# A change to a kernel

A Trainium2 kernel in raw Bass. Each change is traced through the code before it is run; then its result is given, and at the end why.

## The inputs

From the reference program:

~~~python
D_MODEL = 1024
BATCH = 1
SEQ = 256
DEPTH = 2
HEAD_DIM = 64
N_HEADS = 4
MIX_WIDTH = N_HEADS * HEAD_DIM
N_BRANCH = 4
NORM_EPS = 1e-6
MASK_VALUE = -1e30
SB_QBLOCK = 128
RWKV_DECAY_LORA = 64
RWKV_AAA_LORA = 64
RWKV_MV_LORA = 32
RWKV_GATE_LORA = 128
RWKV_GN_EPS = 64e-5
MOBA_BLOCK = 256
MOBA_TOPK = 3
MOBA_QCHUNK = 32
ROPE_THETA = 500000.0
ROPE_DIM = HEAD_DIM // 4
HGRN_CHUNK = 16
D_FF = -(-(8 * D_MODEL) // (3 * 256)) * 256
SB_COLS = 3 * MIX_WIDTH
RWKV_COLS = 3 * MIX_WIDTH + RWKV_DECAY_LORA + RWKV_AAA_LORA + RWKV_GATE_LORA
MOBA_COLS = 3 * MIX_WIDTH
HGRN_COLS = 4 * MIX_WIDTH
SB_OFF = 0
RWKV_OFF = SB_OFF + SB_COLS
MOBA_OFF = RWKV_OFF + RWKV_COLS
HGRN_OFF = MOBA_OFF + MOBA_COLS
GATE_OFF = HGRN_OFF + HGRN_COLS
IN_COLS = GATE_OFF + N_BRANCH * D_MODEL
DEPTH_2 = 1
GRID_W = 64
CTX_LEN = 256
MLA_HEADS = 8
QK_NOPE = 128
QK_ROPE = 64
V_DIM = 128
Q_LORA = 384
KV_LORA = 256
ROPE_BASE = 10000.0
ROPE_PAIRS = QK_ROPE // 4
Q_BLOCK = 128
ML_HEADS = 4
def setup_inputs(seed=0):
    out = dict(first_inputs(seed))
    for name, value in second_inputs(seed + 1).items():
        if name != "x":
            out[name + "_2"] = value
    return out
def setup_inputs(seed=0):
    import zlib
    import numpy as np
    out = dict(_drawn_inputs(seed))
    spreads = {}
    factors = {'rwkv_k_k': 5.491,
     'rwkv_gn_w': 5.96,
     'rwkv_gn_b': 6.034,
     'rwkv_v0': 5.82,
     'hgrn_gn_g': 6.109,
     'final_g': 2.674,
     'ctx_2': 3.308,
     'b_mod_2': 3.99,
     'norm1_2': 8.0,
     'q_norm_2': 8.0,
     'w_uq_2': 3.894,
     'kv_norm_2': 8.0,
     'conv_b_2': 8.0,
     'ml_norm_2': 8.0,
     'ml_skip_2': 8.0,
     'norm2_2': 8.0,
     'final_norm_2': 2.803}
    for name, (base, spread) in spreads.items():
        noise = np.random.default_rng([zlib.crc32(name.encode()), seed]).standard_normal(out[name].shape)
        drawn = base * np.exp(spread * noise) if base else spread * noise
        out[name] = jnp.asarray(drawn.astype(out[name].dtype))
    for name, factor in factors.items():
        out[name] = (out[name] * factor).astype(out[name].dtype)
    return out
~~~

## The kernel

This version passes the check below. Parts that the changes do not touch are left out, as marked.

~~~python
from contextlib import ExitStack
import numpy as np
import concourse.bass as bass
from concourse import mybir
ALU = mybir.AluOpType
ACT = mybir.ActivationFunctionType
F32 = mybir.dt.float32
I32 = mybir.dt.int32
U32 = mybir.dt.uint32
AX = mybir.AxisListType.X
L = 2
DFF = 2816
# ... lines 13 to 20 left out
NSLOT = 3
# ... lines 22 to 24 left out
def constants():
# ... lines 26 to 53 left out
    ch = np.arange(128) % 64
# ... lines 55 to 82 left out
    misc = np.zeros((128, 32), np.float32)
# ... lines 84 to 101 left out
        arrays.append(np.ascontiguousarray(np.concatenate([parts[k] for k in names], 1)))
# ... lines 103 to 121 left out
class Line:
# ... lines 123 to 129 left out
    def mark(self, *names):
        for name in names:
            assert not self.final or self.table[name] == (self.sem, self.n), name
            self.table[name] = (self.sem, self.n)
    def wait_ge(self, *names):
        for name in names:
            if name is None or (not self.final and name not in self.table):
                continue
            self.wait_at(*self.table[name])
# ... lines 139 to 145 left out
    def tt(self, out, x, y, op):
        self.own()
        return self.e.tensor_tensor(out, x, y, op)
    def ts(self, out, x, s1, op0, s2=None, op1=None):
        self.own()
        if s2 is None:
            return self.e.tensor_scalar(out, x, s1, None, op0)
        return self.e.tensor_scalar(out, x, s1, s2, op0, op1)
    def stt(self, out, x, s, y, op0, op1):
        self.own()
        return self.e.scalar_tensor_tensor(out=out, in0=x, scalar=s, in1=y, op0=op0, op1=op1)
# ... lines 157 to 159 left out
    def recip(self, out, x):
        self.own()
        return self.e.reciprocal(out, x)
# ... lines 163 to 168 left out
    def act(self, out, x, f, scale=1.0, bias=None, accum=None):
        self.own()
        kw = {}
        if bias is not None:
            kw["bias"] = bias
        if accum is not None:
            kw["accum_out"] = accum
        return self.e.activation(out, x, f, scale=scale, **kw)
# ... lines 177 to 185 left out
    def then_inc(self, sem, n):
        return self
class Counter:
    def wait_ge(self, sem, value):
        return Counted()
    def matmul(self, *a, **k):
        return Counted()
# ... lines 193 to 213 left out
        for _ in range(n):
# ... lines 215 to 218 left out
def build(nc, a, outs, coff, ooff, ocols):
    with ExitStack() as ctx:
# ... lines 221 to 224 left out
        s_slot = [sem(f"s_slot{i}_landed") for i in range(NSLOT + MORE + LOWER)]
# ... lines 226 to 235 left out
        banks = [ctx.enter_context(nc.psum_tensor(f"ps{i}", [128, 512], F32)) for i in range(8)]
# ... lines 237 to 278 left out
        misc = lambda i: c("misc")[:, i:i + 1]
        flat = lambda z: z.rearrange("p a b -> p (a b)")
# ... lines 281 to 324 left out
        mark = place["top"]
# ... lines 326 to 356 left out
        R.S = alloc(2, 2, 64)
# ... lines 358 to 455 left out
        E = Space()
        E.h2 = alloc(8, 256)
        E.h2t = halves(flat(E.h2))
        E.xs = alloc(8, 128)
        E.sq = flat(E.xs).rearrange("p (a n) -> p a n", a=4)
        E.lg = alloc(2, 16)
        E.rsc = alloc(2)
        E.aff = alloc(2, 16)
        E.rs = alloc(2, 3)
        E.sr = alloc(2, 4)
        E.gg = alloc(8)
        assert place["top"] <= LOW - LOWER * SLOT
        place["top"] = LOW
        E.bi = alloc(2, 512)
        E.Sm = alloc(2, 512)
        E.hid = alloc(2, 512)
        assert place["top"] <= ARENA - MORE * SLOT
        crow = flat(cc)
        top16 = flat(E.hid)
        E.at = halves(top16[:, 0:512])
        E.mx, E.ixu, E.ixf = (top16[:, 512 + 32 * i:544 + 32 * i] for i in range(3))
        E.SG = halves(low[:, top_2 - 256:top_2 + 768])
# ... lines 478 to 484 stand in the diff
        ps = lambda name: banks[bank_of.get(name, 0)][:, :]
        wslot = lambda name: slots[slot_of.get(name, 0)]
        IN1 = [("hq", 2560, 512, "cccc"), ("hg", 3072, 512, "01cc"), ("sq", 0, 512, "cccc"), ("sv", 512, 256, "01"),
               ("mq", 1792, 512, "cccc"), ("mv", 2304, 256, "01")]
        gate_col = lambda n, ch: 3584 + 1024 * n + 512 * ch
        at_ = lambda hd, t: 4 * (hd % 2) + 2 * (hd // 2) + t
# ... lines 491 to 502 left out
        FJOBS += [("d", (half, kc), k0) for half in range(2) for kc in range(3) for k0 in range(0, 8 if kc < 2 else 6, 4)]
# ... lines 504 to 509 left out
        TJOBS = []
        for nm, c0, w, N in IN2:
# ... lines 512 to 520 left out
        V_ORDER = [1, 0, 3, 2]
# ... lines 522 to 530 left out
        def sync_program(S):
            turn = {"n": 0}
            held, landed = {}, {}
            def load(name, *pieces, at=None):
# ... lines 535 to 538 left out
                S.wait_ge(held.get(i))
                for view, src in pieces:
                    S.e.dma_start(view(slots[i]), src).then_inc(s_slot[i], 16)
# ... lines 542 to 545 left out
            def columns(name, view, k, c0, w):
                load(name, (lambda t: t[:, 0:k * w], view[:, k * c0:k * (c0 + w)]))
# ... lines 548 to 568 left out
            S.e.dma_start(col[:, :], a["cols"]).then_inc(s_first, 16)
            S.e.dma_start(flat(x), a["x"]).then_inc(s_first, 16)
            for l in range(L):
                for c0, w in RP_LOADS:
                    columns(f"{l}w{c0}", a["w_in"][l], 8, c0, w)
                    if l == 0 and c0 == RP_LOADS[0][0]:
                        S.e.dma_start(cst0[:, :], a["cst0"]).then_inc(s_cst0, 16)
                if l == 0:
                    S.e.dma_start(early, a["early"]).then_inc(s_par, 16)
                    S.e.dma_start(late, a["late"]).then_inc(s_par, 16)
# ... lines 579 to 585 left out
                for _ in mods:
# ... lines 587 to 589 left out
                for half in range(2):
                    columns(f"{l}o{half}", a["w_out"][l], 8, 512 * half, 512)
                for j in FJOBS:
                    if j[0] == "f" and j[2] == 0:
                        load(fname(l, j), (lambda t: t, a["w_ffn_up"][l, j[1]]))
                    if j[0] == "d" and j[2] == 0:
                        half, kc = j[1]
                        nk = 8 if kc < 2 else 6
                        load(fname(l, j), (lambda t: t[:, 0:nk * 512],
                                           a["w_ffn_down"][l, half, :, 4096 * kc:4096 * kc + 512 * nk]))
            for nm, c0, w, N in IN2:
                for s0 in range(0, w, 512):
                    columns(f"t{nm}{s0}", a["w_in_2"], 8, c0 + s0, min(512, w - s0))
            for ch in range(2):
                columns(f"uq{ch}", a["w_uq_2"], 3, 768 * ch, 768)
            load("qkblk", (lambda t: t[:, 0:2048], a["qk_blocks"]))
            for ch in range(2):
# ... lines 607 to 628 stand in the diff
            turn = {"m": 0, "p": 0, "f": 0, "w": 0}
            pool = {"m": [0, 1, 2, 3, 4], "p": [5, 6, 7], "f": list(range(8)), "w": list(range(8))}
            freed = {}
            ident, ones = c("ident"), c("ones")
            def take_bank(i, made, release):
                PE.wait_ge(freed.get(i))
                bank_of[made] = i
                freed[i] = release
                return banks[i]
            def take(kind, made, release):
                which = pool[kind]
                turn[kind] += 1
                return take_bank(which[(turn[kind] - 1) % len(which)], made, release)
# ... lines 642 to 652 left out
            def units(l, nm, c0, w, parts):
                wt = halves(wslot(f"{l}w{c0}")[:, 0:8 * w], 8)
# ... lines 655 to 677 left out
            def modulation(l):
                PE.wait_ge("cc")
                for g3 in MOD_PARTS[l]:
                    b = take_bank(5, f"mod{g3}.ps", f"mod{g3}.row")
                    for kq in range(4):
# ... lines 683 to 688 left out
                        ins.then_inc(*PE(f"mod{g3}{kq}.used"))
# ... lines 690 to 697 left out
            def rwkv(l):
# ... lines 699 to 728 left out
                one(b[:, :], c("blk"), flat(R.t1)).then_inc(*PE(f"{l}kn.ps"))
# ... lines 730 to 732 left out
                one(b[:, :], c("blk"), flat(R.t1)).then_inc(*PE(f"{l}bo.ps"))
# ... lines 734 to 791 left out
                for t in range(2):
                    if t:
                        PE.wait_ge(f"{l}S")
# ... lines 795 to 821 left out
                    if t == 0:
# ... lines 823 to 828 left out
                        ins.then_inc(*PE(f"{l}S.ps"))
# ... lines 830 to 837 left out
            def stick(l):
# ... lines 839 to 841 left out
                for pr in range(2):
                    hds = (2 * pr, 2 * pr + 1)
                    bs = {hd: take("m", f"{l}sz{hd}.ps", f"{l}lk{hd}") for hd in hds}
                    for hd in hds:
                        one(bs[hd][:, 0:256], kh(hd)[:, 0:128], qh(hd))
                    for hd in hds:
                        one(bs[hd][:, 256:384], kh(hd)[:, 128:256], qh(hd)[:, 128:256]).then_inc(*PE(f"{l}sz{hd}.ps"))
# ... lines 849 to 852 left out
                for pr in range(2):
                    hds = (2 * pr, 2 * pr + 1)
                    bs = {hd: take("m", f"{l}sa{hd}.ps", f"{l}sa{hd}") for hd in hds}
# ... lines 856 to 878 left out
            def moba(l):
# ... lines 880 to 887 left out
                for pr in range(2):
                    hds = (2 * pr, 2 * pr + 1)
                    PE.wait_ge(f"{l}mqk")
                    bs = {hd: take("m", f"{l}ms{hd}.ps", f"{l}mp{hd}") for hd in hds}
# ... lines 892 to 895 left out
                    for hd in hds:
                        PE.e.matmul(bs[hd][:, 0:128], ident, ng, start=False, stop=False)
                        PE.e.matmul(bs[hd][:, 256:384], ident, ng, start=False, stop=True).then_inc(*PE(f"{l}ms{hd}.ps"))
# ... lines 899 to 915 left out
            def hgrn(l):
                bs = [take("m", f"{l}hs{n}.ps", f"{l}hs{n}") for n in range(2)]
# ... lines 918 to 925 left out
                for lev in range(8):
                    bs = [take("m", f"{l}hl{lev}{n}.ps", f"{l}hl{lev}{n}") for n in range(2)]
# ... lines 928 to 974 left out
            def ffn(l):
                turn["f"], turn["m"] = 0, 4
                for m, j in enumerate(FJOBS):
# ... lines 978 to 997 left out
                    else:
                        half, kc = j[1]
                        k0 = 8 * kc + j[2]
                        if k0 == 0:
                            bs = [take_bank(4 * half + i, f"{l}dn{half}{i}.ps", f"{l}x{4 * half + i}") for i in range(4)]
                        for i in range(4):
# ... lines 1004 to 1009 left out
                            if k0 + kn == 22:
                                ins.then_inc(*PE(f"{l}dn{half}{i}.ps"))
# ... lines 1012 to 1014 left out
            for l in range(L):
                pool["m"], pool["p"] = [0, 1, 2, 3, 4], [5, 6, 7]
                rw = rwkv(l)
                for n, i in enumerate(RP):
                    c0, w = next(z for z in RP_LOADS if z[0] <= 768 + 128 * i)
                    ld = f"{l}w{c0}"
# ... lines 1021 to 1025 left out
                    PE.wait_ge(ld)
# ... lines 1027 to 1053 left out
                for half in range(2):
                    w = halves(wslot(f"{l}o{half}")[:, 0:4096], 8)
                    for m in range(4):
                        i = 4 * half + m
                        PE.wait_ge(f"{l}o{half}")
# ... lines 1059 to 1066 left out
            def columns_of(m, part):
                nm, ld, z, o, n, N, end = TJOBS[m]
# ... lines 1069 to 1118 left out
            for j in range(2):
                PE.wait_ge(f"qp{2 * j + 1}0")
                b = take("m", f"qr{j}.ps", f"qr{j}")
                one(b[:, :], c("arot"), flat(T.qpe[:, 2 * j:2 * j + 2, :])).then_inc(*PE(f"qr{j}.ps"))
# ... lines 1123 to 1173 left out
            def stats():
# ... lines 1175 to 1202 left out
                for y, nm, read in ((1, "bf", "lg"), (0, "bi", "gr")):
                    b = take_bank(7, f"{nm}.ps", read)
                    for d in range(2):
                        order = [0, 1, 2, 3] if d == 0 else V_ORDER
# ... lines 1207 to 1225 left out
                one(b[:, 0:32], c("flip"), flat(T.XT[:, 1, :, :])).then_inc(*PE("gn.ps"))
# ... lines 1227 to 1286 left out
            PE.wait_ge("to0")
            bs = [take_bank(i, f"tx{i}.ps", f"x2{i}") for i in range(4)]
# ... lines 1289 to 1297 left out
            PE.wait_ge("to1")
# ... lines 1299 to 1323 left out
            for hh in range(2):
                for t in range(2):
                    b = take_bank(2 * t + hh, f"h2{t}{hh}.ps", f"h2{t}{hh}")
                    transposes([(b[:, 128 * i:128 * i + 128], E.h2[:, 4 * hh + i, 128 * t:128 * t + 128])
                                for i in range(4)]).then_inc(*PE(f"h2{t}{hh}.ps"))
# ... lines 1329 to 1356 left out
            def residual(t, hh):
                for i in range(4):
                    PE.e.matmul(banks[4 + 2 * t + hh][:, 128 * i:128 * i + 128], x[:, 4 * hh + i, 128 * t:128 * t + 128],
# ... lines 1360 to 1365 left out
            between = {(0, "gate", i): (lambda i=i: first_tokens(i + 2)) for i in range(6)}
            between[0, "gate", 6] = slots_of_tokens
            for z in range(2):
                between[0, "up", 4 + z] = lambda z=z: turned_weights(z)
                between[0, "up", 6 + z] = lambda z=z: row("g2b", 6 + z, z, lambda i: mod[:, 40 + i, 0:1])
                for g_ in range(3):
                    between[g_, "down", z] = lambda g_=g_, z=z: tokens_of(g_ + 1, z)
                between[3, "down", z] = lambda z=z: row("fb", z, z, lambda i: pc("final_norm_2", i))
                for t in range(2):
                    between[1, "gate", 1 + 2 * t + z] = lambda t=t, z=z: residual(t, z)
            def stream(g_, nm, lhs, bs):
                for k in range(8):
                    w = wslot(f"e{g_}{nm}{k}").rearrange("p (e n) -> p e n", e=4)
                    PE.wait_ge(f"e{g_}{nm}{k}", f"xs0{k}" if (g_, nm) == (0, "gate") else None)
                    for ch in range(2):
                        for e_ in range(4):
                            ins = PE.e.matmul(bs[ch][32 * e_:32 * e_ + 32, :], lhs(k, e_),
                                              w[:, e_, 512 * ch:512 * ch + 512], start=k == 0, stop=k == 7)
                    ins.then_inc(*PE(f"e{g_}{nm}{k}.used"))
                    if (g_, nm, k) in between:
# ... lines 1386 to 1399 stand in the diff
                mine = lambda k, e_: E.xs[:, k, 32 * e_:32 * e_ + 32]
                if g_:
                    PE.wait_ge(f"xg{g_}1")
                bs = [take_bank(ch, f"eg{g_}{ch}.ps", f"eg{g_}{ch}") for ch in range(2)]
                stream(g_, "gate", mine, bs)
                bs = [take_bank(2 + ch, f"eu{g_}{ch}.ps", f"eu{g_}{ch}") for ch in range(2)]
                stream(g_, "up", mine, bs)
                PE.wait_ge(f"eu{g_}1")
                for ch in range(2):
                    b = take_bank(ch, f"et{g_}{ch}.ps", f"et{g_}{ch}")
                    transposes([(b[:, 128 * i:128 * i + 128], E.hid[:, ch, 128 * i:128 * i + 128])
# ... lines 1411 to 1418 stand in the diff
                return A.act(out, z, Copy)
            def squares(name, sq, src, D):
                A.act(sq, src, ACT.Square, scale=float(D) ** -0.5).then_inc(*A(f"{name}.sq"))
            def inverse_root(name, rs, eps=misc(1)):
                A.wait_ge(f"{name}.ss")
                A.act(rs, ps(f"{name}.ss")[:, 0:rs.shape[1]], Ln, bias=eps).then_inc(*A(f"{name}.ln"))
                A.act(rs, rs, Exp, scale=-0.5).then_inc(*A(f"{name}.rs"))
            def evict(l, nm, i, out, f=Copy, scale=1.0, bias=None, name=None):
                A.wait_ge(f"{l}{nm}{i}.ps")
                A.act(out, ps(f"{l}{nm}{i}.ps")[:, 0:256], f, scale=scale, bias=bias).then_inc(
# ... lines 1429 to 1473 left out
            def rwkv(l):
# ... lines 1475 to 1479 left out
                for i in range(2):
                    A.act(R.av[:, i, :], ps(f"{l}av.ps")[:, 256 * i:256 * i + 256], Tanh, scale=0.5,
                          bias=ha0[:, l, i:i + 1]).then_inc(*A())
# ... lines 1483 to 1489 left out
                if l:
                    yield
                    A.wait_ge(f"{l}vg.ps")
                    for i in range(2):
                        A.act(R.vg[:, i, :], ps(f"{l}vg.ps")[:, 256 * i:256 * i + 256], Tanh, scale=0.5,
                              bias=hv0[:, i:i + 1]).then_inc(*A())
# ... lines 1496 to 1520 left out
                A.act(R.st[:, 1, :], R.st[:, 1, :], Ln, scale=1.0 / 64, bias=misc(2)).then_inc(*A())
# ... lines 1522 to 1524 left out
            def stick(l):
# ... lines 1526 to 1531 left out
                A.act(K.az, K.az, Ln, bias=misc(0)).then_inc(*A(f"{l}az"))
# ... lines 1533 to 1555 left out
            def hgrn(l):
                yield from none(9)
                A.wait_ge(f"{l}hvar")
                A.act(H.st[:, 1, :], H.st[:, 1, :], Ln, scale=1.0 / 64, bias=misc(1)).then_inc(*A())
# ... lines 1560 to 1562 left out
            def split(l, m):
                j = FJOBS[m]
                A.wait_ge(fname(l, j), f"{l}s{m - 3}.used" if m > 2 else None)
                high_part(f"{l}sh{m}", F.buf[m % 3][:, 0, 0:fwidth(j)],
                          wslot(fname(l, j))[:, foff(j):foff(j) + fwidth(j)])
            def split2(m):
                nm, ld, z, o, n, N, end = TJOBS[m]
                A.wait_ge(ld, tused(m - 3))
                high_part(f"tsh{m}", tbuf(m)[:, 0, 0:8 * n], wslot(ld)[:, 2048 * z:2048 * z + 8 * n])
            def context(m):
# ... lines 1573 to 1577 left out
                if 26 <= m < 30:
                    for i in (2 * m - 52, 2 * m - 51):
                        A.wait_ge(f"cn.t{i}")
                        A.act(fr(T.hc[:, 0, 0, i, :]), T.ymla[:, i, :], ACT.Identity, bias=mod[:, i, 1:2]).then_inc(
# ... lines 1582 to 1604 left out
            def begin(l, i, name):
                A.wait_ge(name)
                A.act(B.xg[:, i, :], x[:, i, :], Copy, scale=pc(("norm1_g", l), i)).then_inc(*A(f"{l}xg{i}"))
                A.act(B.gates[:, i, :], x[:, i, :], ACT.Square, scale=1.0 / 32).then_inc(*A())
            A.wait_at(s_first, 32)
            for l in range(L):
                if l == 0:
                    for i in range(4, 8):
                        A.act(B.xg[:, i, :], x[:, i, :], Copy, scale=pc(("norm1_g", 0), i)).then_inc(*A(f"0xg{i}"))
# ... lines 1614 to 1630 left out
                if l == 1:
                    A.e.dma_start(flat(T.ctxT), a["ctx"]).then_inc(s_ctx, 16)
# ... lines 1633 to 1636 left out
                for i in range(8):
                    A.wait_ge(f"{l}xo{i}")
                    A.act(fr(F.hh[:, i, :]), x[:, i, :], Copy, scale=pc(("norm2_g", l), i)).then_inc(*A(f"{l}n2.hi{i}"))
# ... lines 1640 to 1652 left out
            for i in range(8):
                A.wait_ge(f"ln.t{i}")
                A.act(fr(T.hc[:, 1, 0, i, :]), T.ymla[:, i, :], ACT.Identity, bias=mod[:, i, 0:1]).then_inc(*A())
                A.act(T.hx[:, i, :], T.ymla[:, i, :], ACT.Identity, bias=mod[:, i, 0:1]).then_inc(*A(f"hx{i}"))
            inverse_root("fin", T.rs1)
            def xm_out(lo):
                for i in (lo, lo + 1):
                    A.wait_ge(f"xm{i}.ps", "gate_rows.used")
# ... lines 1661 to 1685 left out
            for h in range(2):
                A.wait_ge(f"qk{h}.ps")
                A.act(T.qk[:, 4 * h:4 * h + 4, :], v4(ps(f"qk{h}.ps")), Copy, scale=1.0 / 16).then_inc(*A(f"qk{h}"))
# ... lines 1689 to 1732 left out
            def stats():
# ... lines 1734 to 1738 left out
                A.act(s0, s0, Ln, bias=misc(0)[0:64]).then_inc(*A("lsig"))
# ... lines 1740 to 1754 left out
            for i in range(8):
                A.act(T.xs[:, i, :], T.xc[:, i, 256:512], Copy, scale=pc("ml_skip_2", i)).then_inc(*A(f"xs_{i}"))
# ... lines 1757 to 1761 left out
            def cell(d, q):
                for hd in (q, q + 2):
# ... lines 1764 to 1768 left out
                    for s4 in range(4):
                        A.act(T.AE[d, q][:, s4, :], ps(f"mb{d}{hd}.ps")[:, 0:256], ACT.Relu,
                              bias=stat(d, "g", s4)[:, hd:hd + 1]).then_inc(*A())
# ... lines 1772 to 1783 left out
            A.act(T.ss, T.ss, Ln, scale=1.0 / 256, bias=misc(1)).then_inc(*A())
# ... lines 1785 to 1792 left out
            for i in range(8):
                A.wait_ge(f"x2{i}", "gg")
                A.act(E.h2[:, i, :], x[:, i, :], Copy, scale=E.gg[:, i:i + 1]).then_inc(*A(f"z{i}.x"))
            A.wait_ge("tok.ss")
            A.act(E.rsc, ps("tok.ss")[:, 0:2], ACT.Sqrt, scale=1.0 / 1024, bias=misc(1)).then_inc(*A("tok.sqrt"))
# ... lines 1798 to 1800 left out
            for t in range(2):
                for hh in range(2):
                    A.wait_ge("h210.ps" if (t, hh) == (0, 0) else "h201.ps" if t == 0 else "h211.ps")
                    A.act(E.h2t[:, t, 512 * hh:512 * hh + 512], ps(f"h2{t}{hh}.ps"), Copy,
                          scale=E.rsc[:, t:t + 1]).then_inc(*A(f"h2{t}{hh}"))
            def slots_out(i, z):
                return A.act(E.xs[:, i, :], z, ACT.Identity, bias=mod[:, 24 + i, 0:1])
# ... lines 1808 to 1810 left out
            for g_ in range(4):
                A.wait_ge(f"e{g_}gate7.used", "bi2")
                for ch in range(2):
                    A.act(E.hid[:, ch, :], ps(f"eg{g_}{ch}.ps"), ACT.Silu).then_inc(*A(f"eg{g_}{ch}"))
# ... lines 1815 to 1821 left out
                for h in range(2):
                    if g_ < 3:
                        A.wait_ge(f"xg{g_ + 1}{h}.ps")
                        for i in range(4):
                            ins = slots_out(4 * h + i, ps(f"xg{g_ + 1}{h}.ps")[:, 128 * i:128 * i + 128])
                            ins.then_inc(*(A(f"xg{g_ + 1}{h}") if i == 3 else A()))
                    else:
# ... lines 1829 to 1841 stand in the diff
                V.wait_ge(f"{name}.rs")
                for i in range(n):
                    V.stt(dst[:, i, :], src[:, i, :], gcol[:, i:i + 1], rs, mul, mul).then_inc(*V())
                    if shift is not None:
                        V.ts(dst[:, i, :], dst[:, i, :], g2[:, i:i + 1], mul, shift[:, i:i + 1], add).then_inc(*V())
                    V.mark(f"{name}.h{i}")
                V.mark(f"{name}.out")
            def one_plus_inverse(z, name=None):
                V.ts(z, z, 1.0, add).then_inc(*V())
                V.recip(z, z).then_inc(*V(name) if name else V())
# ... lines 1852 to 1858 left out
            def none(n):
                for _ in range(n):
                    yield
            def input_unit(l, nm, i):
                if nm == "hg" and i > 1:
                    hg = B.hg[:, i - 2, :]
                    V.wait_ge(f"{l}hg{i}.th")
                    V.stt(hg, hg, 1.0, ps(f"{l}hg{i}.ps")[:, 0:256], add, mul).then_inc(*V(f"{l}hg{i}.out"))
# ... lines 1867 to 1894 left out
            def rwkv(l):
# ... lines 1896 to 1904 left out
                else:
# ... lines 1906 to 1911 left out
                    V.stt(R.dv, R.vg, 1.0, R.dv, add, mul).then_inc(*V())
                    V.stt(R.v, R.dv, 0.5, R.v, mul, add).then_inc(*V(f"{l}v"))
# ... lines 1914 to 1924 left out
                for i in range(2):
                    V.stt(R.t1[:, i, :], R.r[:, i, :], pc(("rwkv_r_k", l), i), R.k[:, i, :], mul, mul).then_inc(*V())
# ... lines 1927 to 1933 left out
                V.recip(R.em, chk(R.ee)[:, :, :, 0]).then_inc(*V())
                for i in range(2):
                    V.stt(R.AR[:, i, :, 0, :], chk(R.kk)[:, i], -1.0, chk(R.ee)[:, i], mul, mul).then_inc(*V())
# ... lines 1937 to 1970 left out
                for t in range(2):
# ... lines 1972 to 1982 left out
                    if t == 0:
                        V.wait_ge(f"{l}S.ps")
                        for i in range(2):
                            V.ts(R.S[:, 0, i, :], ps(f"{l}S.ps")[:, 64 * i:64 * i + 64], R.ec[:, i, 127:128],
                                 mul).then_inc(*V())
                            V.ts(R.S[:, 1, i, :], R.S[:, 0, i, :], R.em[:, i, 1:2], mul).then_inc(*V())
# ... lines 1989 to 2019 left out
            def moba(l):
# ... lines 2021 to 2027 left out
                for pr in range(2):
# ... lines 2029 to 2035 left out
                    for hd in hds:
                        V.wait_ge(f"{l}mp{hd}")
                        V.recip(M.st[:, hd, :, 0:1], M.st[:, hd, :, 2:3]).then_inc(*V())
# ... lines 2039 to 2087 left out
            def branch(l, n, buf, between=None):
                for mm in range(4):
# ... lines 2090 to 2093 left out
                    if n == 1:
                        V.stt(B.mg[:, two, :], B.mg[:, two, :], 1.0, b, add, mul).then_inc(*V(f"{l}b{n}{mm}"))
                    else:
                        V.stt(B.tm, buf[:, two, :], 1.0, b, add, mul).then_inc(*V(f"{l}b{n}{mm}"))
# ... lines 2098 to 2102 left out
            def split(l, m):
                j = FJOBS[m]
                w_ = fwidth(j)
                V.wait_ge(f"{l}sh{m}", f"{l}s{m - 3}.used" if m > 2 else None)
# ... lines 2107 to 2110 left out
            def split2(m):
                nm, ld, z, o, n, N, end = TJOBS[m]
# ... lines 2113 to 2116 left out
            def context(m):
# ... lines 2118 to 2140 left out
                if 26 <= m < 30:
                    V.wait_ge("cn.rs")
                    for i in (2 * m - 52, 2 * m - 51):
                        V.stt(T.ymla[:, i, :], T.ctxT[:, i, :], gain_c[:, i:i + 1], T.crs, mul, mul).then_inc(
# ... lines 2145 to 2154 left out
            def ffn(l):
# ... lines 2156 to 2174 left out
                for m, j in enumerate(FJOBS):
# ... lines 2176 to 2185 left out
                    if j[0] == "d" and j[1][1] == 2 and j[2] == 4:
                        half = j[1][0]
                        for i in range(4):
                            V.wait_ge(f"{l}dn{half}{i}.ps")
                            xi = x[:, 4 * half + i, :]
                            V.tt(xi, xi, ps(f"{l}dn{half}{i}.ps")[:, 0:256], add).then_inc(*V(f"{l}x{4 * half + i}"))
                            if l == 1:
                                V.stt(fin_sq[:, 4 * half + i, :], xi, z_col[:, 4 * half + i:4 * half + i + 1], xi, mul,
                                      mul).then_inc(*V("z1.sq") if half and i == 3 else V())
# ... lines 2195 to 2210 left out
            for l in range(L):
# ... lines 2212 to 2218 left out
                for n, i in enumerate(RP):
                    V.stt(B.h[:, n, :], x[:, n, :], pc(("norm1_g", l), n), B.rs, mul, mul).then_inc(*V(f"{l}h{n}"))
# ... lines 2221 to 2223 left out
                    V.stt(R.p[:, i, :], R.p[:, i, :], pc(("rwkv_mu", l), i), R.rp[:, i, 1:257], mul, add).then_inc(
# ... lines 2225 to 2262 left out
                for i in range(8):
                    V.wait_ge(f"{l}xo{i}.ps")
                    V.stt(x[:, i, :], ps(f"{l}xo{i}.ps")[:, 0:256], 0.5, x[:, i, :], mul, add).then_inc(*V(f"{l}xo{i}"))
                    V.wait_ge(f"{l}n2.hi{i}")
                    V.stt(fr(F.hl[:, i, :]), x[:, i, :], pc(("norm2_g", l), i), F.hh[:, i, :], mul, sub).then_inc(
# ... lines 2268 to 2276 left out
            for i in range(8):
                V.stt(T.ymla[:, i, :], x[:, i, :], gain_x[:, i:i + 1], T.R, mul, mul).then_inc(*V(f"ln.t{i}"))
# ... lines 2279 to 2283 left out
            def conv(lo, hi_):
                for i in range(lo, hi_):
# ... lines 2286 to 2289 left out
                    for o in range(1, 5):
                        V.stt(d, src(o), pc("conv_w_2", 8 * o + i), d, mul, add).then_inc(*V())
# ... lines 2292 to 2316 left out
            V.wait_ge("ukv1.used")
            V.memset(T.gtp, 0.0).then_inc(*V())
            V.memset(T.onr, 1.0).then_inc(*V("qn.read"))
            def gates2():
                def out(nm, i):
                    if nm == "gm":
# ... lines 2323 to 2325 left out
                        V.stt(T.sgz[:, i, :], T.sgz[:, i, :], 1.0, g, add, mul).then_inc(*V(f"gz{i}"))
                    if nm == "ga":
                        V.wait_ge(f"ga{i}", f"ao{i}")
                        V.stt(T.ymla[:, i, :], T.gtm[:, i % 2, :], 1.0, T.ymla[:, i, :], add, mul).then_inc(*V(f"gy{i}"))
                for nm, c0, o in GATES2:
                    yield from late(4, lambda i, nm=nm, o=o: out(nm, o // 128 + i))
            def heads_of(q):
                st, P = T.ast[q], T.P[q]
                for hd in range(q, 8, 3):
# ... lines 2335 to 2340 left out
                    for t in range(2):
                        V.wait_ge(f"aP{hd}{t}")
                        V.recip(st[:, t, 0:1], st[:, t, 2:3]).then_inc(*V())
# ... lines 2344 to 2347 left out
            def stats():
# ... lines 2349 to 2363 left out
                V.stt(s0, ps("bf.ps")[0:64, :], 0.0, s0, ALU.min, sub).then_inc(*V("lg"))
# ... lines 2365 to 2407 left out
            def cell(d, q):
                AE, dn = T.AE[d, q], T.dn[d, q]
                for hd in (q, q + 2):
# ... lines 2411 to 2419 left out
                    for t in range(2):
# ... lines 2421 to 2424 left out
                        V.stt(dn[:, 0:1], dn[:, 2:3], T.em[:, d, t, hd:hd + 1], b[:, 256:257], big, big).then_inc(*V())
                        V.recip(dn[:, 1:2], dn[:, 0:1]).then_inc(*V())
# ... lines 2427 to 2429 left out
                        else:
                            V.stt(hv, b[:, 0:256], dn[:, 1:2], hv, mul, add).then_inc(*V(f"ch{d}{hd}{t}"))
# ... lines 2432 to 2441 left out
            for i in range(8):
                y = T.yT[:, i, :]
                V.wait_ge(f"xs_{i}")
                V.stt(y, y, pc("ml_norm_2", i), T.xs[:, i, :], mul, add).then_inc(*V())
                V.tt(y, y, T.sgz[:, i, :], mul).then_inc(*V())
                V.stt(y, y, 0.5, T.ymla[:, i, :], mul, add).then_inc(*V(f"yT{i}"))
            V.tt(E.gg, sc2, pc("norm2_2", 0, 8), mul).then_inc(*V("gg"))
            for lo, hi_ in ((0, 4), (4, 5), (5, 6), (6, 7), (7, 8)):
                for i in range(lo, hi_):
                    V.wait_ge(f"tx{i}.ps")
                    V.stt(x[:, i, :], ps(f"tx{i}.ps")[:, 0:256], mod_half[:, i:i + 1], x[:, i, :], mul, add).then_inc(
# ... lines 2453 to 2459 left out
            V.recip(E.rsc, E.rsc).then_inc(*V())
            V.wait_ge("crow")
            for t in range(2):
                V.wait_ge(f"lgt{t}.ps")
                V.stt(E.lg[:, t, :], ps(f"lgt{t}.ps")[:, 0:16], E.rsc[:, t:t + 1], crow, mul, add).then_inc(
# ... lines 2465 to 2470 left out
            V.recip(E.rs[:, :, 0], E.rs[:, :, 2]).then_inc(*V())
# ... lines 2472 to 2495 left out
            V.tt(E.Sm[:, :, 0:128], ps("bx.ps")[:, 0:128].unsqueeze(1).to_broadcast([128, 2, 128]),
                 c("misc")[:, 4:6].unsqueeze(2).to_broadcast([128, 2, 128]), ALU.is_equal).then_inc(*V())
# ... lines 2498 to 2501 left out
            for t in range(2):
                V.ts(E.Sm[:, t, 128:512], ps("bx.ps")[:, 128:512], misc(4 + t), ALU.is_equal).then_inc(*V())
# ... lines 2504 to 2506 left out
                V.tt(E.SG[:, t, :], E.Sm[:, t, :], ps("by.ps"), mul).then_inc(*V())
            V.mark("SG")
            for g_ in range(4):
                V.wait_ge(f"e{g_}up7.used", f"eg{g_}1")
                for ch in range(2):
                    V.tt(E.hid[:, ch, :], E.hid[:, ch, :], ps(f"eu{g_}{ch}.ps"), mul).then_inc(*V(f"eu{g_}{ch}"))
# ... lines 2513 to 2532 stand in the diff
                                         ("v", s_v, vector_program), ("sp", s_out, sync_program)):
                    q = Line(Counter(), s, table, False)
                    q.name = name
                    program(q)
                for name, s, program in (("pe", s_pe, tensor_program), ("sp", s_out, sync_program)):
                    q = Line(Counter(), s, table, False)
# ... lines 2539 to 2546 left out
        def _(e):
            start("sp", e, s_out, sync_program)
        @block.scalar
        def _(e):
            start("a", e, s_a, scalar_program)
        @block.vector
        def _(e):
            start("v", e, s_v, vector_program)
        @block.tensor
        def _(e):
# ... lines 2557 to 2569 left out
def rows_on_partitions(v, k):
    v = np.asarray(v)
    return v.reshape(k, 128, v.shape[-1]).transpose(1, 0, 2).reshape(128, -1)
def column_blocks(v, widths):
    v = np.asarray(v)
    ends = np.cumsum(widths)
    return np.concatenate([rows_on_partitions(v[:, e - w:e], v.shape[0] // 128) for e, w in zip(ends, widths)], 1)
def pack_weights(inputs):
# ... lines 2578 to 2582 left out
    out["w_ffn_up"] = [[np.concatenate([rows_on_partitions(w[nm][l][:, 256 * ch:256 * ch + 256], 8)
                                        for nm in ("w_ffn_gate", "w_ffn_up")], 1) for ch in range(11)] for l in range(L)]
    out["w_ffn_down"] = [[np.concatenate([rows_on_partitions(w["w_ffn_down"][l][1024 * kc:1024 * kc + 1024,
                                                                                512 * half:512 * half + 512],
                                                             8 if kc < 2 else 6) for kc in range(3)], 1)
                          for half in range(2)] for l in range(L)]
# ... lines 2589 to 2591 left out
    w2 = np.concatenate([w2[:, 0:704], w2[:, 640:704], w2[:, 704:]], 1)
    out["w_in_2"] = column_blocks(w2, [256, 128, 256, 128] + 4 * [256] + 6 * [512])
    uq = np.asarray(inputs["w_uq_2"][0]).reshape(384, 2, 4, 192)
    uq = np.concatenate([uq[..., 0:128].reshape(384, 2, 512), uq[..., 128:192].reshape(384, 2, 256)], 2)
    out["w_uq_2"] = column_blocks(uq.reshape(384, 1536), [768, 768])
    out["w_ukv_2"] = column_blocks(inputs["w_ukv_2"][0], [1024, 1024])
    out["w_out_2"] = column_blocks(inputs["w_out_2"][0], [512, 512])
# ... lines 2599 to 2604 stand in the diff
    for l in range(L):
        out[0:64, 256 * l:256 * l + 256] = inputs["rwkv_w2"][l]
        out[64, 256 * l:256 * l + 256] = inputs["rwkv_w0"][l]
        out[64:128, 512 + 256 * l:768 + 256 * l] = inputs["rwkv_a2"][l]
        out[:, 1024 + 256 * l:1280 + 256 * l] = inputs["rwkv_g2"][l]
    out[:, 1536:1600] = rows_on_partitions(inputs["rwkv_v1"][0], 2)
    out[0:32, 1600:1856] = inputs["rwkv_v2"][0]
    return np.ascontiguousarray(np.concatenate([first, out], 1))
def pack_late(inputs):
    out = np.zeros((128, LATE), np.float32)
    out[:, 0:128] = rows_on_partitions(inputs["w_router_2"][0], 8)
    out[0, 128:144] = np.asarray(inputs["b_gate_2"]).reshape(16)
    return out
def pack_gate_rows(v):
    v = np.asarray(v).reshape(24, 32, 1, 4, 16) * np.ones((1, 1, 4, 1, 1), np.float32)
    return np.ascontiguousarray(v.reshape(24, 128, 64).transpose(1, 0, 2).reshape(128, 1536))
def turned_blocks(inputs):
    out = np.zeros((128, 2, 8, 32, 4), np.float32)
    for z, nm in enumerate(("w_qblk_2", "w_kblk_2")):
        v = np.asarray(inputs[nm]).reshape(8, 32, 4, 4)
        for b in range(32):
            out[4 * b:4 * b + 4, z, :, b, :] = v[:, b].transpose(2, 0, 1)
    return np.ascontiguousarray(out.reshape(128, 2048))
def pack_columns(inputs):
    out = []
    def put(v, n):
        out.append(np.asarray(v).reshape(n, 128).T)
# ... lines 2632 to 2665 left out
~~~

## The check

Each version is built for the chip and then run in the instruction-level simulator with its race detector on. The run must end, and the outputs must be finite and agree with the reference within bounds. A version can fail by a data race, a semaphore race, a deadlock, NaN or inf, wrong values, a read of memory that it has not written, or a refusal by the build. The simulator fills memory that was never written with NaN and refuses most reads of bytes that still belong to an earlier tile.

## Change 1, to the kernel above

~~~diff
--- before.py
+++ after.py
@@ -478,7 +478,7 @@
         assert coff["e16"][1] >= 768
         E.SGT = flat(E.bi).rearrange("p (a n) -> p a n", a=4)
         E.hT = flat(E.hid).rearrange("p (a n) -> p a n", a=8)
-        E.y = flat(E.hid)
+        E.y = [flat(E.hid) for _ in range(3)] + [flat(E.h2)[:, 0:1024]]
         E.g2b, E.fb = flat(E.SG), flat(E.Sm)
         E.ot = halves(flat(x))
         table, slot_of, bank_of = {}, {}, {}
@@ -607,22 +607,23 @@
                 columns(f"ukv{ch}", a["w_ukv_2"], 2, 1024 * ch, 1024)
             for nm, c0, o in GATES2:
                 columns(f"t{nm}{o}", a["w_in_2"], 8, c0 + o, 512)
-            for half in range(2):
-                columns(f"to{half}", a["w_out_2"], 8, 512 * half, 512)
-            ring_ = [(turn["n"] + i) % NSLOT for i in range(NSLOT)]
-            order = ring_[:1] + [5, 6, 7, 8] + [3, 4] + [9, 10] + ring_[1:]
+            columns("to0", a["w_out_2"], 8, 0, 512)
+            ring_ = [(turn["n"] + 1 + i) % NSLOT for i in range(NSLOT)]
+            order = [5, 6, 7, 8] + ring_[:1] + [3, 4] + [9, 10] + ring_[1:]
             n = 0
             for g_ in range(4):
                 for nm in ("gate", "up", "down"):
                     for k in range(8):
-                        if n == 1:
+                        if n == 0:
                             S.wait_ge("cells.pe", "cells.v", "cells.a")
+                        if n == 2:
+                            columns("to1", a["w_out_2"], 8, 512, 512)
                         if n == 5:
                             S.wait_ge("yT7", "gates2.pe")
                         load(f"e{g_}{nm}{k}", (lambda t: t, a[f"w_e_{nm}_2"][g_, k]), at=order[n % len(order)])
                         n += 1
             for t in range(2):
-                S.wait_ge(f"out{t}")
+                S.wait_ge(f"out{t}.v", f"out{t}.a")
                 S.e.dma_start(outs[0, 128 * t:128 * t + 128, :], E.ot[:, t, :]).then_inc(s_out, 16)
             S.e.wait_ge(s_out, 32)
         def tensor_program(PE):
@@ -1386,14 +1387,31 @@
                         between[g_, nm, k]()
                     if g_ and nm == "gate" and k == 0:
                         combine(g_ - 1)
-            def combine(g_):
-                for t in range(2):
-                    for ch in range(2):
+            def last_down(bs):
+                for ch in range(2):
+                    for n in range(4):
+                        ld = f"e3down{4 * ch + n}"
+                        w = wslot(ld).rearrange("p (k e n) -> p k e n", k=2, e=4)
+                        PE.wait_ge(ld)
+                        for z in range(2):
+                            k = 2 * n + z
+                            for e_ in range(4):
+                                ins = PE.e.matmul(bs[ch][32 * e_:32 * e_ + 32, :], E.hT[:, k, 32 * e_:32 * e_ + 32],
+                                                  w[:, z, e_, :], start=k == 0, stop=k == 7)
+                        ins.then_inc(*PE(f"{ld}.used"))
+                        if (3, "down", 4 * ch + n) in between:
+                            between[3, "down", 4 * ch + n]()
+                        if ch and n == 1:
+                            combine(3, (0,))
+                combine(3, (1,))
+            def combine(g_, halves_=(0, 1)):
+                for ch in halves_:
+                    for t in range(2):
                         PE.wait_ge(f"y{g_}{ch}", "sgt0", "sgt1")
                         if g_ == 0:
                             take_bank(4 + 2 * t + ch, f"acc{t}{ch}.ps", f"os{t}{ch}")
                         ins = PE.e.matmul(banks[4 + 2 * t + ch][:, :], E.SGT[:, g_, 128 * t:128 * t + 128],
-                                          E.y[:, 512 * ch:512 * ch + 512], start=g_ == 0, stop=g_ == 3)
+                                          E.y[g_][:, 512 * ch:512 * ch + 512], start=g_ == 0, stop=g_ == 3)
                         if g_ == 3:
                             ins.then_inc(*PE(f"acc{t}{ch}"))
             for g_ in range(4):
@@ -1411,8 +1429,10 @@
                                 for i in range(4)]).then_inc(*PE(f"et{g_}{ch}.ps"))
                 PE.wait_ge(f"et{g_}1")
                 bs = [take_bank(2 + ch, f"ed{g_}{ch}.ps", f"y{g_}{ch}") for ch in range(2)]
-                stream(g_, "down", lambda k, e_: E.hT[:, k, 32 * e_:32 * e_ + 32], bs)
-            combine(3)
+                if g_ < 3:
+                    stream(g_, "down", lambda k, e_: E.hT[:, k, 32 * e_:32 * e_ + 32], bs)
+                else:
+                    last_down(bs)
         def scalar_program(A):
             Exp, Ln, Copy, Tanh = ACT.Exp, ACT.Ln, ACT.Copy, ACT.Tanh
             def take_copy(out, z):
@@ -1829,13 +1849,16 @@
                         A.wait_ge(f"fb{h}.ps")
                         take_copy(E.fb[:, 512 * h:512 * h + 512], ps(f"fb{h}.ps")).then_inc(*A(f"fb{h}"))
             A.e.preload_act_table(ACT.Sqrt)
-            for t in range(2):
-                for ch in range(2):
+            for ch in range(2):
+                for t in range(2):
                     A.wait_ge(f"acc{t}{ch}")
                     A.act(flat(E.xs)[:, 512 * ch:512 * ch + 512], banks[4 + 2 * t + ch][:, :], ACT.Square,
                           accum=E.sr[:, t, ch:ch + 1]).then_inc(*A(f"osq{t}{ch}"))
-                A.wait_ge(f"oss{t}")
-                A.act(E.sr[:, t, 3:4], E.sr[:, t, 2:3], ACT.Sqrt, scale=1.0 / 1024, bias=misc(1)).then_inc(*A(f"ort{t}"))
+            A.wait_ge("oss")
+            A.act(E.sr[:, :, 3:4], E.sr[:, :, 2:3], ACT.Sqrt, scale=1.0 / 1024, bias=misc(1)).then_inc(*A("ort"))
+            A.wait_ge("orr")
+            for t in range(2):
+                A.act(E.ot[:, t, 512:1024], E.ot[:, t, 512:1024], Copy, scale=E.sr[:, t, 0:1]).then_inc(*A(f"out{t}.a"))
         def vector_program(V):
             mul, add, sub, big = ALU.mult, ALU.add, ALU.subtract, ALU.max
             def scaled(name, dst, src, n, gcol, rs, g2=None, shift=None):
@@ -2513,20 +2536,22 @@
                 for ch in range(2):
                     V.wait_ge(f"et{g_}{ch}.ps")
                     V.cp(E.hT[:, 4 * ch:4 * ch + 4, :], v4(ps(f"et{g_}{ch}.ps"))).then_inc(*V(f"et{g_}{ch}"))
-                V.wait_ge(f"e{g_}down7.used", "g2b1")
                 for ch in range(2):
-                    V.tt(E.y[:, 512 * ch:512 * ch + 512], ps(f"ed{g_}{ch}.ps"),
+                    V.wait_ge(f"e{g_}down{7 if g_ < 3 else 4 * ch + 3}.used", "g2b1")
+                    V.tt(E.y[g_][:, 512 * ch:512 * ch + 512], ps(f"ed{g_}{ch}.ps"),
                          E.g2b[:, 512 * ch:512 * ch + 512], mul).then_inc(*V(f"y{g_}{ch}"))
-            V.wait_ge("fb1")
+                    if g_ == 3:
+                        V.wait_ge("fb1")
+                        o = slice(512 * ch, 512 * ch + 512)
+                        for t in range(2):
+                            V.wait_ge(f"acc{t}{ch}")
+                            V.tt(E.ot[:, t, o], banks[4 + 2 * t + ch][:, :], E.fb[:, o], mul).then_inc(*V())
+            V.wait_ge("osq11")
+            V.tt(E.sr[:, :, 2:3], E.sr[:, :, 0:1], E.sr[:, :, 1:2], add).then_inc(*V("oss"))
+            V.wait_ge("ort")
+            V.recip(E.sr[:, :, 0:1], E.sr[:, :, 3:4]).then_inc(*V("orr"))
             for t in range(2):
-                V.wait_ge(f"osq{t}1")
-                V.tt(E.sr[:, t, 2:3], E.sr[:, t, 0:1], E.sr[:, t, 1:2], add).then_inc(*V(f"oss{t}"))
-                V.wait_ge(f"ort{t}")
-                V.recip(E.sr[:, t, 0:1], E.sr[:, t, 3:4]).then_inc(*V())
-                for ch in range(2):
-                    o = slice(512 * ch, 512 * ch + 512)
-                    V.stt(E.ot[:, t, o], banks[4 + 2 * t + ch][:, :], E.sr[:, t, 0:1], E.fb[:, o], mul, mul).then_inc(*V())
-                V.mark(f"out{t}")
+                V.ts(E.ot[:, t, 0:512], E.ot[:, t, 0:512], E.sr[:, t, 0:1], mul).then_inc(*V(f"out{t}.v"))
         for final in (False, True):
             if not final:
                 for name, s, program in (("pe", s_pe, tensor_program), ("a", s_a, scalar_program),
@@ -2599,6 +2624,9 @@
     for nm in ("gate", "up", "down"):
         v = np.asarray(inputs[f"w_e_{nm}_2"][0]).reshape(4, 4, 8, 128, 1024)
         out[f"w_e_{nm}_2"] = v.transpose(0, 2, 3, 1, 4).reshape(4, 8, 128, 4096)
+        if nm == "down":
+            last = v[3].reshape(4, 4, 2, 128, 2, 512).transpose(4, 1, 3, 2, 0, 5).reshape(8, 128, 4096)
+            out["w_e_down_2"] = np.concatenate([out["w_e_down_2"][:3], last[None]], 0)
     return {n: np.ascontiguousarray(np.asarray(v)) for n, v in out.items()}
 def pack_early(inputs, first):
     out = np.zeros((128, EARLY), np.float32)
~~~

### Trace

1. Hunks in order.
 - `E.y` becomes a list: groups 0 to 2 stay in `E.hid`, group 3 goes to the first 1024 columns of `E.h2`.
 - Sync program: `to1` moves behind two expert loads, the slot order rotates, the cells wait moves to n = 0, and the final store waits on `out{t}.v` and `out{t}.a`.
 - PE: new `last_down`, and `combine` takes halves with ch as the outer loop (banks 4 to 7).
 - PE: group 3 calls `last_down`.
 - ScalarE: squares run ch outer, one square root covers both t, and ScalarE scales columns 512:1024 of `E.ot`.
 - VectorE: y is made per half, `E.ot` is written as acc times fb early, then scaled in place.
 - Host: group 3 of `w_e_down_2` is repacked.

2. Does `E.y[3]` overwrite live bytes? `E.h2 = alloc(8, 256)` has 2048 columns, so 0:1024 is in bounds and is `E.h2t[:, 0, :]`. The visible schedule places its last readers, `tokens_of(3, z)`, at `between[2, "down", z]`. The y write waits `e3down3.used`, a later increment of the same PE, and matmuls complete in program order. The move also keeps `E.hT`, which lies in `E.hid`, intact while half 1 is still multiplied. Groups 0 to 2 wait for `down7.used` for both halves, so hT is dead there.

3. Slots. Let N be the ring position after `to0`, so `to0` sits in (N+2)%3. The order is 5, 6, 7, 8, N+1, 3, 4, 9, 10, N+2, N.
 - n=0 waits for the cells and then fills 5; n=1 fills 6.
 - `to1` then takes N, provided explicit loads do not advance `turn`. That line is left out.
 - n=5 waits `yT7` and fills 3. The old code also filled 3 at n=5.
 - n=9 takes N+2 behind `to0`'s release, n=10 takes N behind `to1`'s, and n=11 takes slot 5 again behind `e0gate0.used`.
 `S.wait_ge(held.get(i))` guards each reuse. If explicit loads did advance `turn`, `to1` would follow `to0` in one slot, which is still guarded.

4. Can the later `to1` deadlock? The DMA queue waits for the cells, which need only earlier loads, the `uq`, `ukv` and gate loads among them. The PE's wait for `to1` comes after `to0`, and nothing before that needs an expert tile. No cycle is visible.

5. Packing. `v[3]` has axes e, k, p, col = (4, 8, 128, 1024). The reshape gives (e, n, z, p, ch, 512), and `transpose(4, 1, 3, 2, 0, 5)` gives ch, n, p, z, e, col. Row 4*ch+n therefore holds (z e col), and the reader uses `"p (k e n) -> p k e n"` with k=2 and e=4. For ch=1, n=2, z=1 the tile is 6 and k=5, matching `k = 2 * n + z`. The concatenated shape stays (4, 8, 128, 4096).

6. PSUM groups in `last_down`. `bs[ch][32 * e_:32 * e_ + 32, :]` puts each e in its own quadrant, with start at k=0 and stop at k=7. The Trainium skill's PSUM page confines the bit clear to one bank and the written quadrants, so the four open groups do not disturb one another. Half 0 uses bank 2 and half 1 bank 3, so VectorE's read of bank 2 after `e3down3.used` does not touch the bank being written.

7. The fb rows. `between[3, "down", z]` exists for z = 0 and 1. `last_down` calls it at 4*ch+n = 0 and 1, both in half 0, so each row is issued once.

8. Waits around the tail. PE issues tiles 0 to 5, then `combine(3, (0,))`, which waits `y30`. VectorE makes `y30` after `e3down3.used`, waits `fb1`, then `acc00` and `acc10`. ScalarE makes `fb1` before its squares. PE issues both acc matmuls, finishes tiles 6 and 7, then waits `y31`. VectorE gets there after `acc10`. No cycle.

9. Combine for groups 0 to 2. The loop swap changes only the order of banks 4, 6, 5, 7. The start at g=0 still precedes `residual` at g=1, and only group 3 stops. Sums are unchanged.

10. The tail in SBUF. `E.ot` overlays x. The `residual` matmuls that read x precede `acc00` in PE order. ScalarE's square output overwrites `E.xs` only after `acc00`, later than group 3's gate and up reads. VectorE waits `osq11`, sums [128,2,1] views, and marks `oss`. ScalarE writes column 3 and marks `ort`. VectorE writes column 0 and marks `orr`. Then VectorE scales columns 0:512 and ScalarE 512:1024, and the store waits on both. These reads and writes are ordered, and the fp32 scalar operands are legal.

11. Who touches banks 4 to 7 after the acc matmul? ScalarE:
 `A.wait_ge(f"acc{t}{ch}")` then `A.act(..., banks[4 + 2 * t + ch][:, :], ACT.Square, ...)`.
 VectorE now has:
 `V.wait_ge(f"acc{t}{ch}")` then `V.tt(E.ot[:, t, o], banks[4 + 2 * t + ch][:, :], E.fb[:, o], mul)`.
 First trip (t=0, ch=0): both wait for `acc00`, and both read all 512 columns and 128 partitions of bank 4. VectorE's other condition, `fb1`, belongs to an earlier ScalarE instruction. It does not place the Square before or after the multiply.

12. Does another wait separate them? VectorE's first wait for a square is `osq11`, placed after all four multiplies. ScalarE's first wait for VectorE in this tail is `oss`, after all four squares. So (t=1, ch=0) in bank 6, (0,1) in bank 5 and (1,1) in bank 7 are likewise unordered pairs. In the removed code the multiply followed `ort{t}`, which followed both squares of that t, so the same bank was never read by both engines at once. The removed `V.wait_ge(f"ort{t}")` took that ordering along.

13. Are two reads harmless? Not according to the PSUM page of the Trainium skill: ScalarE-read against VectorE-read of the same bank and quadrant raised `PSUM_COLLISION` on every measured execute, and colliding readers mostly got wrong data. The matching start condition makes overlap likely here. Whether the simulator's detector counts a pair of reads is not shown in the printed code.

14. Weighing. Placement, packing, deadlock order and the in-place scaling all close. The one open place is the unordered pair of reads on bank 4, repeated on 6, 5 and 7. It is a bank conflict between two engines released by one increment, so a bank conflict report is forecast at the first Square and multiply after `acc00`. The remaining doubt is a detector that ignores read pairs, in which case this version would pass.

Verdict before the run: it fails with a data race (chance of passing: 45 in 100).

### Result

The version failed with a data race.

~~~text
PsumBankConflict: PSUM bank conflict (core 0): DVE READ(ps4) and the earlier Activation READ(ps4) both use PSUM bank 4, partitions 0-31, and nothing orders them: the earlier instruction is Activation instruction #681 and engine DVE is only synchronized with Activation instructions through #680.
Prior Instruction I-2370 : ACT Activation wait:S[s_a_results]>=677 out=[dt.float32@low_set+6072:[[15456, 128], [1, 512]], dt.float32@low_set+7168:[[15456, 128], [1, 1]]] in=[dt.float32@ps4_set:[[512, 128], [1, 512]], 0, 1, 0] func=ActivationFunctionType.Square  update:S[s_a_results]++1
Current Instruction I-5402 : DVE TensorTensor wait:S[s_v_results]>=1204 out=[dt.float32@low_set:[[15456, 128], [1, 512]]] in=[dt.float32@ps4_set:[[512, 128], [1, 512]], dt.float32@high_set+1024:[[27776, 128], [1, 512]]] op=AluOpType.mult  update:S[s_v_results]++1
~~~

## Trying a fix

Steps 11 and 12 found this: Activation #681 is the Square of (t=0, ch=0) on `ps4`, and the DVE TensorTensor is the multiply by `E.fb`, synchronized only through #680. Each multiply also needs `osq{t}{ch}`, which covers banks 4, 6, 5 and 7 and keeps the early multiply.

~~~diff
--- before.py
+++ after.py
@@ -2545,5 +2545,5 @@
                         o = slice(512 * ch, 512 * ch + 512)
                         for t in range(2):
-                            V.wait_ge(f"acc{t}{ch}")
+                            V.wait_ge(f"acc{t}{ch}", f"osq{t}{ch}")
                             V.tt(E.ot[:, t, o], banks[4 + 2 * t + ch][:, :], E.fb[:, o], mul).then_inc(*V())
             V.wait_ge("osq11")
~~~

Each multiply now starts after the Square of its own bank, so all four pairs of reads are ordered. No cycle arises: the squares of half 0 need only `acc00` and `acc10`, which precede `y31`, and the squares of half 1 need no later VectorE result. No memory or instruction output is added. What remains is a hidden fault in the in-place scaling of `E.ot` or in the left-out lines, which weighs little. Chance of passing: 88 in 100.

The patched version passed the check.

The pass confirms that ordering each multiply after the Square of its bank clears the report; the patched version was not run on a chip. The patch cures the fault on banks 4, 6, 5 and 7. It gives up any overlap of a multiply with the Square of its own bank, which is the overlap at fault, and keeps the rest of the change. The added wait makes `V.wait_ge("osq11")` redundant but harmless.

## Why change 1 failed

The deciding rule is in the message and also in the Trainium skill's PSUM page: two engines on one bank and quadrant collide, reads against reads included. By that page a chip is harmed if the reads overlap, with error 1004 and mostly wrong data. Before the change, VectorE's reads of banks 4 to 7 came after `V.wait_ge(f"ort{t}")`, which follows both squares of that t.

The trace in hindsight. The forecast was right, and for the reported cause. Steps 11 and 12 decided it, and both hold. The result settles the doubt of steps 13 and 14: the simulator does count a pair of reads. Step 3 rested on the left-out lines of `load` for `turn`. Step 2 leaned on the left-out body of `tokens_of`. Step 4 rested on left-out lines for the loads that the cells need. The patched version's pass bears out that no other fault of the change stops the check.

To carry over. When a change moves one engine's PSUM reads or writes, or removes a wait before them, check that they are still ordered against every other engine's access to the same bank and quadrant, reads against reads included.
